# A change to a kernel

A Trainium2 kernel in raw Bass. Each change is traced through the code before it is run; then its result is given, and at the end why.

## The inputs

From the reference program:

~~~python
D_MODEL = 1024
BATCH = 1
SEQ = 512
DEPTH = 2
GRID_W = 64
CTX_LEN = 256
N_MIXERS = 2
GQA_HEADS = 16
GQA_KV_HEADS = 4
GQA_GROUP = GQA_HEADS // GQA_KV_HEADS
GQA_HEAD_DIM = D_MODEL // GQA_HEADS
MLA_HEADS = 16
MLA_Q_RANK = (3 * D_MODEL) // 8
MLA_KV_RANK = D_MODEL // 4
MLA_NOPE_DIM = 64
MLA_ROPE_DIM = 32
MLA_V_DIM = 64
FFN_HIDDEN = 4 * D_MODEL
ROPE_THETA = 10000.0
Q_BLOCK = 128
NORM_EPS = 1e-6
DEEPNORM_ALPHA = (2.0 * DEPTH) ** 0.25
DEEPNORM_BETA = (8.0 * DEPTH) ** -0.25
DEPTH_2 = 1
GLA_HEADS = 4
GLA_DK = D_MODEL // 16
GLA_DV = D_MODEL // 8
GLA_RANK = 16
GLA_GATE_NORM = 16.0
ML_HEADS = 4
ML_DK = D_MODEL // 16
ML_DV = D_MODEL // 8
ML_CONV = 4
S5_GROUP = 16
S5_WIDTH = D_MODEL // 2
S5_GROUPS = S5_WIDTH // S5_GROUP
S5_STATE = 64
S5_DT_MIN = 0.001
S5_DT_MAX = 0.1
CHUNK = 64
FFN_HIDDEN_2 = ((8 * D_MODEL + 767) // 768) * 256
N_BRANCH = 3
RMS_EPS = 1e-6
IN_DIM = sum(IN_SIZES)
_drawn_inputs = setup_inputs
def setup_inputs(seed=0):
    out = dict(first_inputs(seed))
    for name, value in second_inputs(seed + 1).items():
        if name != "x":
            out[name + "_2"] = value
    return out
def setup_inputs(seed=0):
    import zlib
    import numpy as np
    out = dict(_drawn_inputs(seed))
    spreads = {}
    factors = {'gqa_q_norm': 8.0,
     'gqa_k_norm': 8.0,
     'mla_q_norm': 8.0,
     'mla_kv_norm': 8.0,
     'ml_conv_b_2': 2.891,
     'ml_i_b_2': 5.979,
     's5_lam_re_2': 200.0,
     's5_glu_b_2': 38.403,
     'branch_gate_b_2': 8.0,
     's5_lam_im_2': 34.496,
     's5_log_step_2': 44.32,
     's5_b_re_2': 48.704,
     's5_b_im_2': 45.248,
     's5_c_re_2': 45.128,
     's5_c_im_2': 47.688}
    for name, (base, spread) in spreads.items():
        noise = np.random.default_rng([zlib.crc32(name.encode()), seed]).standard_normal(out[name].shape)
        drawn = base * np.exp(spread * noise) if base else spread * noise
        out[name] = jnp.asarray(drawn.astype(out[name].dtype))
    for name, factor in factors.items():
        out[name] = (out[name] * factor).astype(out[name].dtype)
    return out
~~~

## The kernel

This version passes the check below. Parts that the changes do not touch are left out, as marked.

~~~python
import itertools
from contextlib import ExitStack
import numpy as np
import concourse.bass as bass
from concourse import mybir
F32 = mybir.dt.float32
I8 = mybir.dt.uint8
BF = mybir.dt.bfloat16
I32 = mybir.dt.int32
ALU = mybir.AluOpType
ACT = mybir.ActivationFunctionType
AX = mybir.AxisListType
MUL, ADD, SUB, MAX, MIN = ALU.mult, ALU.add, ALU.subtract, ALU.max, ALU.min
COPY, IDENT, SQUARE, EXP, LN, SIGM, RELU = (ACT.Copy, ACT.Identity, ACT.Square, ACT.Exp, ACT.Ln, ACT.Sigmoid, ACT.Relu)
# ... lines 15 to 20 left out
class Done:
    counting = True
    def __init__(self, sem, by=1):
        self.sem, self.by, self.at = sem, by, {}
        self.again()
    def again(self):
        self.n, self.seen = 0, {}
    def mark(self, *names):
        self.n += self.by
        for name in names:
            self.at[name] = self.n
        return self.by
    def wait_ge(self, e, *names):
        v = max(self.at.get(name, 0) for name in names) if names else self.n
        assert Done.counting or all(name in self.at for name in names), names
        if v > self.seen.get(id(e), 0):
            self.seen[id(e)] = v
            e.wait_ge(self.sem, v)
class Counting:
    def then_inc(self, *_):
        return self
# ... lines 42 to 99 left out
def build(nc, a, out):
    ctx = ExitStack()
    with ctx:
        dones = []
        def done(name, by=1):
            dones.append(Done(ctx.enter_context(nc.semaphore(name)), by))
            return dones[-1]
        pe, ac, dv, po = done("pe_done"), done("act_done"), done("dve_done"), done("pool_done")
# ... lines 108 to 118 left out
        def sb(name, shape, dt=F32):
            return ctx.enter_context(nc.sbuf_tensor(name, shape, dt))
# ... lines 121 to 125 left out
        GT = sb("GT", [128, 4, 512])
# ... lines 127 to 130 left out
        STATS = sb("STAT", [128, 1280])
# ... lines 132 to 134 left out
        PS = ctx.enter_context(nc.psum_tensor("PS", [128, 8, 512], F32))
# ... lines 136 to 160 left out
        rings = {"dense": singles(*range(6)), "five": singles(*range(5)), "small": singles(6, 7), "side": singles(7), "side5": singles(5),
                 "S": [(0, 1), (2, 3)], "T": singles(4, 5), "T3": singles(4, 5, 7), "O": singles(6), "O2": singles(7), "columns": singles(0), "first": singles(2, 3), "x": singles(4, 5, 6, 7),
                 "last": singles(*range(8)), "mix": singles(*range(5)), "mix0": singles(0), "mix2": singles(0, 1), "mixs": singles(1, 2, 3, 4), "mixh": singles(3, 1, 2, 0), "mix4": singles(4), "mix3": singles(2, 3, 4), "s5": singles(5, 6), "s5y": singles(7)}
        turn_of, used_by, bank_of = {}, {}, {}
        def bank(e, ring, name):
            i = turn_of.get(ring, 0)
            turn_of[ring] = i + 1
            place = rings[ring][i % len(rings[ring])]
            for b in place:
                old = ("free", used_by.get(b))
                for reader in (ac, dv):
                    if old in reader.at:
                        reader.wait_ge(e, old)
                used_by[b] = name
            bank_of[name] = place[0]
            return bank_of[name]
        def at(name, n, off=0):
            return PS[:, :, :].rearrange("p a b -> p (a b)")[:, bank_of[name] * 512 + off:bank_of[name] * 512 + off + n]
# ... lines 179 to 266 left out
        def sums(e, tag, src, units, nks, rhs, segs, then=None, whole=False, ring="dense", first=0, front=None):
# ... lines 268 to 305 left out
        def through(tag, i=0, c=0):
# ... lines 307 to 363 left out
        def setup_sp(e):
# ... lines 365 to 381 left out
            e.dma_start(EB[:, 0:1024].rearrange("p (a n) -> p a n", n=512), a["k_turn"][0:2].rearrange("a p n -> p a n")).then_inc(at_turn[0].sem, at_turn[0].mark("gqa"))
# ... lines 383 to 418 left out
        def one_more(e, bias, n, name):
            scales = bias.rearrange("p (a b) -> p a b", b=24)[:, :, 8:8 + n]
            e.tensor_scalar(scales, scales, 1.0, None, ADD).then_inc(dv.sem, dv.mark(("bias", name)))
        def setup_dve(e):
# ... lines 423 to 428 left out
            e.tensor_copy(SM[:, 0:128], ps(bank_of["first columns"], 128)).then_inc(dv.sem, dv.mark("first columns", ("free", "first columns")))
# ... lines 430 to 433 left out
            ac.wait_ge(e, "exp c")
            e.tensor_scalar(sx, sx, 1.0, None, ADD).then_inc(dv.sem, dv.mark())
            dv.wait_ge(e)
            e.reciprocal(sx, sx).then_inc(dv.sem, dv.mark())
# ... lines 438 to 447 left out
        def silu_act(e):
            dv.wait_ge(e, "sx")
            e.activation(sx, sx, EXP, scale=-1.0).then_inc(ac.sem, ac.mark("exp c"))
# ... lines 451 to 458 left out
        def ada_pe(e, name, t, ring="side"):
# ... lines 460 to 466 left out
                m = e.matmul(ps(bank_of[name, "sums", g], 512, slice(32 * j, 32 * j + 32)), SIL[:, pair, k, :], v[:, 0, j * 512:(j + 1) * 512], start=k == 0, stop=k == 7)
            m.then_inc(pe.sem, pe.mark(("w", w), *([(name, "sums", g)] if k == 7 else [])))
        def ada_act(e, name, g):
            pe.wait_ge(e, (name, "sums", g))
# ... lines 471 to 473 left out
            e.activation(MROWS, ps(bank_of[name, "sums", g]), COPY).then_inc(ac.sem, ac.mark((name, "rows", g), ("free", (name, "sums", g))))
        def ada_turn_pe(e, name, g, ring="side"):
# ... lines 476 to 480 left out
        def ada_dve(e, name, g):
            _, nv, _, bias, dst = mods[name]
# ... lines 483 to 486 left out
            dv.wait_ge(e, ("bias", name))
            e.tensor_tensor(o, x, y, ADD).then_inc(dv.sem, dv.mark((name, "mods", g), ("free", ("turned", name, g))))
        def first_mods_pe(e, pair, h):
# ... lines 490 to 494 left out
            o = ps(bank_of["ada0", "sums", 0])[:, 128 * pair:128 * pair + 128]
# ... lines 496 to 499 left out
            if h:
                m.then_inc(pe.sem, pe.mark(("ada0", "sums", 0, pair), *([("ada0", "sums", 0)] if pair == 3 else [])))
        def first_turn_pe(e, pair):
            if pair == 0:
                bank(e, "first", ("turned", "ada0", 0))
            ac.wait_ge(e, ("ada0", "rows", 0, pair))
            c = slice(128 * pair, 128 * pair + 128)
            e.transpose(ps(bank_of["turned", "ada0", 0])[:, c], MROWS[:, c], ident).then_inc(pe.sem, pe.mark(("turned", "ada0", 0, pair), *([("turned", "ada0", 0)] if pair == 3 else [])))
        def first_rows_act(e, pair):
            pe.wait_ge(e, ("ada0", "sums", 0, pair))
            c = slice(128 * pair, 128 * pair + 128)
            e.activation(MROWS[:, c], ps(bank_of["ada0", "sums", 0])[:, c], COPY).then_inc(ac.sem, ac.mark(("ada0", "rows", 0, pair), *([("free", ("ada0", "sums", 0))] if pair == 3 else [])))
        def first_mods_dve(e, pair):
# ... lines 513 to 515 left out
            pe.wait_ge(e, ("turned", "ada0", 0, pair))
            dv.wait_ge(e, ("bias", "ada0"))
            e.tensor_tensor(o, x, y, ADD).then_inc(dv.sem, dv.mark(("ada0", "mods", 0, pair), *([("free", ("turned", "ada0", 0))] if pair == 3 else [])))
        BESIDE = {"wo0": ([("ada0", t) for t in range(16, 24)], 2, 4, "side5")}
        def beside_sum(stage, n):
            if stage not in BESIDE:
                return None, None
            ts, per, sums, _ = BESIDE[stage]
            unit, r = divmod(n, sums)
# ... lines 525 to 571 left out
        def summed_act(e, r):
            pe.wait_ge(e, ("summed", r), ("round turned", r - 1) if r else ("turned", "ada0", 2))
# ... lines 574 to 580 left out
        def round_dve(e, r):
            name, g, chunks, nv = ROUNDS[r]
            _, _, _, bias, dst = mods[name]
            nc_, c0 = len(chunks), 16 * g + 4 * chunks[0]
            pe.wait_ge(e, ("round turned", r))
            dv.wait_ge(e, ("bias", name))
# ... lines 587 to 617 left out
        def latent_act(e, pair):
            for f in (2 * pair, 2 * pair + 1):
                A, B = mod_ab(0, 0, f, 0)
                (ac if f < 4 else dv).wait_ge(e, *X_READY[f, 0])
                dv.wait_ge(e, ("ada0", "mods", 0, pair))
                e.activation(hseg(f, 0)[0], seg(X, f, 0), IDENT, scale=A, bias=B).then_inc(ac.sem, ac.mark(("h0", "in", f, 0)))
        def context_act(e, pair):
            for f in (2 * pair, 2 * pair + 1):
                A, B = mod_ab(0, 0, f, 1)
                (ac if f < 4 else dv).wait_ge(e, *X_READY[f, 1])
                dv.wait_ge(e, ("ada0", "mods", 0, pair))
                e.activation(hseg(f, 1)[0], seg(X, f, 1), IDENT, scale=A, bias=B).then_inc(ac.sem, ac.mark())
                e.activation(MYC[f], seg(X, f, 1), IDENT, scale=A, bias=B).then_inc(ac.sem, ac.mark(("y", "in", f, 1), ("h0", "in", f, 1)))
        def latent_dve(e, pair):
            for f in (2 * pair, 2 * pair + 1):
# ... lines 633 to 635 left out
                dv.wait_ge(e, ("ada0", "mods", 0, pair))
# ... lines 637 to 703 left out
        V_ = arena2(12288, 6, 260)
        VH = [V_[:, i, :, :].rearrange("p a (h n) -> p a h n", n=65) for i in range(2)]
# ... lines 706 to 783 left out
        def q_moves_sp(e):
            moves = iter(range(16))
            for last, n in ((("ada0", 9), 2), (("ada0", 10), 1), (("ada0", 11), 3), (("ada0", 12), 1), (("ada0", 13), 3),
                            (("ada0", 14), 1), (("ada0", 15), 3), (("v", 0, 0), 2)):
# ... lines 788 to 810 left out
        def qkv_act(e):
            def first(u):
                key, s = QU[u]
                raw, sq, n = qkv_bufs(u)
                if u == 16:
                    ada_act(e, "ada0", 1)
# ... lines 817 to 825 left out
            def second(u):
                raw, sq, n = qkv_bufs(u)
                pe.wait_ge(e, ("head", u))
                e.activation(sq, ps(bank_of["head", u], n), LN, bias=epsc, scale=1.0 / 64).then_inc(ac.sem, ac.mark(("free", ("head", u))))
                ac.wait_ge(e)
                e.activation(sq, sq, EXP, scale=-0.5).then_inc(ac.sem, ac.mark(("rstd", u)))
# ... lines 832 to 841 left out
            def v(j):
                pe.wait_ge(e, ("v", j))
                e.activation(VH[0][:, j, :, 0:64], ps(bank_of["v", j], 256).rearrange("p (h n) -> p h n", n=64), COPY).then_inc(ac.sem, ac.mark(("v0", j)))
            qkv_steps(first, second, third, v, beside)
        def qkv_dve(e):
# ... lines 847 to 854 left out
            def beside(u):
                if u % 4 == 1 and u < NQ:
                    low_halves(e, next_tiles("qkv", QU[u][0] // 2))
                if u == 17:
                    ada_dve(e, "ada0", 1)
# ... lines 860 to 864 left out
            def third(u):
                key, s = QU[u]
                raw, sq, n = qkv_bufs(u)
                if s == 0:
                    if u == 0:
                        at_turn[0].wait_ge(e, "gqa")
# ... lines 871 to 882 left out
                e.tensor_tensor(k_at(2 * mk + 1, s, HI)[1], raw[HI], k_at(2 * mk + 1, s, HI)[0], SUB).then_inc(dv.sem, dv.mark())
                dv.wait_ge(e)
                for h in range(2):
                    e.tensor_copy(k_at(2 * mk, s, HI)[h], k_at(2 * mk, s, LO)[h]).then_inc(dv.sem, dv.mark())
                    e.tensor_copy(k_at(2 * mk + 1, s, LO)[h], k_at(2 * mk + 1, s, HI)[h]).then_inc(dv.sem, dv.mark(("k", u)))
            def v(j):
                ac.wait_ge(e, ("v0", j))
# ... lines 890 to 898 stand in the diff
                raw, sq, n = qkv_bufs(u)
                if s == 0:
                    pe.wait_ge(e, ("swap", u))
                    e.tensor_tensor(raw, raw, TURN[:, 0, :], MUL).then_inc(po.sem, po.mark(("cos", u)))
                if key < 8:
                    ac.wait_ge(e, ("q0", u))
                    e.tensor_tensor(q_halves(u)[1], raw, q_halves(u)[0], SUB).then_inc(po.sem, po.mark(("q low", u)))
        class Pass:
# ... lines 907 to 913 stand in the diff
                g, i = divmod(r, 4 * self.nq)
                return 4 * g + i % 4, i // 4
            def sums(self, r, n=1):
# ... lines 917 to 923 stand in the diff
                return [H[:, i, h // 2:h // 2 + 2, o:o + 128] for i in range(2)]
        class Attention:
            def __init__(self, tag, order, P, PT):
                self.tag, self.order, self.P, self.PT = tag, order, P, PT
                self.n = len(order)
                self.steps = self.n + 7
            def scores_at(self, u):
                return at(("S", self.tag, u), self.order[u][0].keys[1])
            def p(self, u):
                return self.P[u % 3][:, 0:self.order[u][0].keys[1]]
            def pt(self, u, i):
                a_, b_ = self.order[u][0].parts[i]
                return [self.PT[u % 3][:, j, a_:b_, :] for j in range(2)]
            def turned_at(self, u, i):
                a_, b_ = self.order[u][0].parts[i]
                return at(("T", self.tag, u, i), (b_ - a_) * 128).rearrange("p (k n) -> p k n", n=128)
            def largest(self, u):
                return SM[:, 684 + u % 4:685 + u % 4]
            def last_part(self, u):
                return len(self.order[u][0].parts) - 1
            def group_at(self, u):
                if 0 <= u < self.n and self.order[u][1] % 4 == 3:
                    A, r = self.order[u]
                    return A, r // 4
        def attention_pe(e, Q):
            t = Q.tag
            def scores(u):
                A, r = Q.order[u]
                h, j = A.unit(r)
                q, k = A.q(e, h, A.qtiles[j]), A.k(e, h)
                bank(e, "S", ("S", t, u))
                k0, n = A.keys
                for c0, c1 in [(0, 512), (512, n)] if n > 512 else [(0, n)]:
                    o, x = at(("S", t, u), c1 - c0, c0), [x[:, k0 + c0:k0 + c1] for x in k]
                    if A.stacked:
                        e.matmul(o, q, x[0], start=True, stop=False)
                        m = e.matmul(o, q, x[1], start=False, stop=True)
                    else:
                        m = mm3(e, o, q, x, True, True)
                m.then_inc(pe.sem, pe.mark(("S", t, u)))
            def turn(u):
# ... lines 965 to 986 stand in the diff
                m.then_inc(pe.sem, pe.mark(("OT", A.tag, g)))
            for i in range(Q.steps):
                if i < Q.n:
                    scores(i)
                if 0 <= i - 2 < Q.n:
                    turn(i - 2)
                if 0 <= i - 3 < Q.n:
# ... lines 994 to 999 stand in the diff
            def exponent(u):
                A, r = Q.order[u]
# ... lines 1002 to 1010 stand in the diff
            def high(u):
                for i in range(len(Q.order[u][0].parts)):
                    if u > 2:
                        pe.wait_ge(e, ("W", t, u - 3))
                    pe.wait_ge(e, ("T", t, u, i))
                    e.activation(Q.pt(u, i)[0], Q.turned_at(u, i), COPY).then_inc(ac.sem, ac.mark(("high", t, u, i)))
            def out_high(A, g):
                pe.wait_ge(e, ("OT", A.tag, g))
                e.activation(A.out(g)[0], at(("OT", A.tag, g), 256).rearrange("p (k n) -> p k n", n=128), COPY).then_inc(ac.sem, ac.mark(("out high", A.tag, g)))
            for i in range(Q.steps):
                if 0 <= i - 1 < Q.n:
                    exponent(i - 1)
                if 0 <= i - 2 < Q.n:
                    high(i - 2)
                if i in QUARTERS:
                    pe.wait_ge(e, done)
                    high_quarter(e, QUARTERS[i])
                if whole := Q.group_at(i - 6):
                    out_high(*whole)
        def attention_dve(e, Q):
            t = Q.tag
# ... lines 1032 to 1043 stand in the diff
                e.tensor_tensor(A.OT[g % 2].rearrange("p (h n) -> p h n", n=64), A.O_at(g)[:, :, 0:64], sums.unsqueeze(2).to_broadcast([128, 4, 64]), MUL).then_inc(dv.sem, dv.mark(("out", A.tag, g), ("free", ("O", A.tag, g))))
            def largest(u):
                if u > 3:
                    ac.wait_ge(e, ("exp", t, u - 4))
                pe.wait_ge(e, ("S", t, u))
                e.tensor_reduce(Q.largest(u), Q.scores_at(u), AX.X, MAX, negate=True).then_inc(dv.sem, dv.mark(("max", t, u)))
            def low(u):
                for i in range(len(Q.order[u][0].parts)):
                    hi, lo = Q.pt(u, i)
                    ac.wait_ge(e, ("high", t, u, i))
                    e.tensor_tensor(lo, Q.turned_at(u, i), hi, SUB).then_inc(dv.sem, dv.mark(("low", t, u), ("free", ("T", t, u, i))))
            def out_low(A, g):
                hi, lo = A.out(g)
                ac.wait_ge(e, ("out high", A.tag, g))
                e.tensor_tensor(lo, at(("OT", A.tag, g), 256).rearrange("p (k n) -> p k n", n=128), hi, SUB).then_inc(dv.sem, dv.mark(("o", A.tag, g), ("free", ("OT", A.tag, g))))
            for i in range(Q.steps):
                if whole := Q.group_at(i - 4):
                    divide(i - 4, *whole)
                if i < Q.n:
                    largest(i)
                if 0 <= i - 2 < Q.n:
# ... lines 1065 to 1067 left out
                if whole := Q.group_at(i - 6):
                    out_low(*whole)
        GP = [arena(13848 + i * 768, 768) for i in range(3)]
        GPT = [arena2(9216 + i * 768, 6, 128) for i in range(3)]
        GOT = [arena(16152 + i * 256, 256) for i in range(4)]
        def gqa_q(e, h, j):
            u = QU.index((h // 2, 0 if j < 4 else 1))
            at_q[u % 6].wait_ge(e, ("q", u))
            return q_[:, h % 2, h // 2, j * 128:(j + 1) * 128]
        def gqa_k(e, h):
            i = 8 + h // 8
            dv.wait_ge(e, ("k", QU.index((i, 0))), ("k", QU.index((i, 1))))
            return [k_[:, i, h // 4, :] for i in range(2)]
# ... lines 1081 to 1091 stand in the diff
        SEG_OF = {0: 0, 1: 1, 2: 0, 3: 0}
        def of_tokens(buf, s):
            return buf[:, SEG[s][0]:SEG[s][0] + SEG[s][1]]
        def shift_at(s):
            return of_tokens(STATS, s)
        factor_at = shift_at
        def part_sums_at(s):
            return of_tokens(EB, s)
# ... lines 1100 to 1113 left out
        def out_sums_pe(e, tag, src, nks, rhs, segs, ring="dense"):
            P, ns = PARTS[segs], len(segs)
            n_ = iter(range(6 * ns + 2 * len(P)))
            def shift(s):
                b = bank(e, ring, ("shift", tag, s))
# ... lines 1119 to 1129 left out
            def late(p):
                bank(e, "small", ("mean", tag, p))
                bank(e, ring, ("mean square", tag, p))
                dv.wait_ge(e, "halves")
                ac.wait_ge(e, ("part sums", tag, SEG_OF[p]))
                e.matmul(at(("mean", tag, p), 256), SUMS_OF[0], part_sums_at(p), start=True, stop=False)
                dv.wait_ge(e, ("xs", tag, 6, p))
                e.matmul(at(("mean", tag, p), 256), mat["mean"], seg(X, 6, p), start=False, stop=False)
                e.matmul(at(("mean square", tag, p), 256), SUMS_OF[1], part_sums_at(p), start=True, stop=False)
                ac.wait_ge(e, ("sq", tag, 6, p))
                e.matmul(at(("mean square", tag, p), 256), mat["mean"], square_at(6, p, segs), start=False, stop=False).then_inc(pe.sem, pe.mark(("late", tag, p)))
            def final(p):
                dv.wait_ge(e, ("xs", tag, 7, p))
                e.matmul(at(("mean", tag, p), 256), mat["mean"], seg(X, 7, p), start=False, stop=True).then_inc(pe.sem, pe.mark(("mean", tag, p)))
                ac.wait_ge(e, ("sq", tag, 7, p))
                e.matmul(at(("mean square", tag, p), 256), mat["mean"], square_at(7, p, segs), start=False, stop=True).then_inc(pe.sem, pe.mark(("mean square", tag, p)))
# ... lines 1146 to 1153 left out
            linear(e, tag, src, OUT[:3], nks, rhs, segs, then, ring=ring, front=lambda e, i, c: weighed_pe(e, tag, (i, c)))
            c0, nc_, ms = OUT[3]
            k0, kt = 0, sum(nks)
            for c, nk in enumerate(nks):
                w, hi, lo = tile(e, (tag, 3, c), src[k0 * 128:(k0 + nk) * 128, c0:c0 + nc_], nk, nc_)
                weighed_pe(e, tag, (3, c))
                for i, p in enumerate(P):
                    for key, off, M in ms:
                        if k0 == 0:
                            bank(e, ring, (tag, key, p))
# ... lines 1164 to 1166 left out
                        if (key, p) == (7, P[-1]):
# ... lines 1168 to 1179 left out
        def first_sums_pe(e, tag, src, unit, segs, before, beside, ring="dense"):
            c0, nc_, ms = unit
            w, hi, lo = tile(e, (tag, 0, 0), src[:, c0:c0 + nc_], 8, nc_)
            beside()
            for p in PARTS[segs]:
                s = SEG_OF[p]
                o = 256 if p == 3 else 0
                if p != 3:
                    for key, _, _ in ms:
                        bank(e, ring, (tag, key, s))
                for k in range(8):
                    dv.wait_ge(e, ("h", before, k, p))
                    for key, off, M in ms:
                        m = mm3(e, at((tag, key, s), 256, o), (hi[:, k, off:off + M], lo[:, k, off:off + M]), hseg(k, p), k == 0, k == 7)
                        if k == 7 and p != 2:
                            m.then_inc(pe.sem, pe.mark((tag, key, s), *([("w", w)] if (key, p) == (ms[-1][0], PARTS[segs][-1]) else [])))
        def out_sums_act(e, tag, nks, segs, mod, following, old):
            P, last = PARTS[segs], len(nks) - 1
# ... lines 1198 to 1204 left out
            def part_sums(s):
# ... lines 1206 to 1208 left out
                e.activation(part_sums_at(s), ps(bank_of["two", tag, s], SEG[s][1]), COPY, scale=1.0 / 32).then_inc(ac.sem, ac.mark(("part sums", tag, s), ("free", ("two", tag, s))))
            def high(f, p):
                B = col(f"ln1{SEG_OF[p]}", 8)[:, f:f + 1]
                dv.wait_ge(e, ("hx", tag, f, p))
                e.activation(hseg(f, p)[0], normed_at(f, p, segs), IDENT, bias=B).then_inc(ac.sem, ac.mark(("h0", tag, f, p)))
# ... lines 1214 to 1234 left out
            for i, p in enumerate(P):
                pe.wait_ge(e, ("mean", tag, p))
                e.activation(mean_at(p), at(("mean", tag, p), 256), COPY).then_inc(ac.sem, ac.mark(("mean", tag, p)))
                e.activation(factor_at(p), at(("mean", tag, p), 256), SQUARE).then_inc(ac.sem, ac.mark(("mean sq", tag, p), ("free", ("mean", tag, p))))
                dv.wait_ge(e, ("variance", tag, p))
                e.activation(factor_at(p), factor_at(p), LN, bias=epsa if tag == "wo0" else epsc).then_inc(ac.sem, ac.mark())
                ac.wait_ge(e)
                e.activation(factor_at(p), factor_at(p), EXP, scale=-0.5).then_inc(ac.sem, ac.mark(("factor", tag, p)))
# ... lines 1243 to 1254 left out
        def out_sums_dve(e, tag, nks, segs, i, j, x_by, ln, mod, following):
            P, last = PARTS[segs], len(nks) - 1
# ... lines 1257 to 1280 left out
            def scaled(f, p):
# ... lines 1282 to 1284 left out
                if mod:
                    if m > 3:
                        dv.wait_ge(e, ("h", tag, (m - 4) % 8, P[(m - 4) // 8]))
# ... lines 1288 to 1327 left out
            for n, p in enumerate(P):
# ... lines 1329 to 1331 left out
                e.tensor_tensor(factor_at(p), at(("mean square", tag, p), 256), factor_at(p), SUB).then_inc(dv.sem, dv.mark(("variance", tag, p), ("free", ("mean square", tag, p))))
# ... lines 1333 to 1428 left out
        def tables_dve(e):
# ... lines 1430 to 1503 left out
            e.reciprocal(F_, F_).then_inc(dv.sem, dv.mark())
# ... lines 1505 to 1567 left out
        MPT = [arena2(20480 + i * 768, 6, 128) for i in range(3)]
        MOT = [arena(22784 + i * 256, 256) for i in range(2)]
        MP = [GT[:, :, :].rearrange("p a b -> p (a b)")[:, i * 768:(i + 1) * 768] for i in range(2)] + [STATS[:, 0:768]]
# ... lines 1571 to 1595 left out
        def mla_in_pe(e):
            WI = a["mla_w_in"][0]
            def square(n):
# ... lines 1599 to 1603 left out
                e.matmul(ps(bank_of["rms", name], SEG[s][1]), mat["ones"], RT[n % 2][:, 0:SEG[s][1]], start=(name, m, s) == mine[0], stop=(name, m, s) == mine[-1]).then_inc(pe.sem, pe.mark(("rms", n)))
# ... lines 1605 to 1613 left out
        def root_act(e, name):
# ... lines 1615 to 1617 left out
            e.activation(STAT[o][:, 0:w], ps(bank_of["rms", name], w), LN, bias=epsc, scale=1.0 / count).then_inc(ac.sem, ac.mark(("free", ("rms", name))))
            ac.wait_ge(e)
            e.activation(STAT[o][:, 0:w], STAT[o][:, 0:w], EXP, scale=-0.5).then_inc(ac.sem, ac.mark(("rstd", name)))
# ... lines 1621 to 1649 left out
        def mla_in_dve(e):
# ... lines 1651 to 1663 left out
            at_turn[1].wait_ge(e, "mla")
# ... lines 1665 to 1671 left out
        def mla_in_pool(e):
            at_table.wait_ge(e, ("table", 15))
            dv.wait_ge(e, ("centred", "w20", 7, 1))
            e.dma_start(TURN, a["k_turn"][2:4].rearrange("a p n -> p a n")).then_inc(at_turn[1].sem, at_turn[1].mark("mla"))
            dv.wait_ge(e, ("h", "w20", 7, 1))
            zeros_pool(e, AR[:, 0:12288], 384)
            at_turn[1].wait_ge(e, "mla")
# ... lines 1679 to 1754 left out
        def heads_pe(e):
# ... lines 1756 to 1760 left out
            kn = sums(e, "kn", a["mla_w_ukv"][0], KN, [2], ckv_of, (0, 1))
# ... lines 1762 to 1766 left out
            for n, (j, b) in enumerate(UV):
                bank(e, "dense", ("uv", j, b))
                for k in range(2):
                    dv.wait_ge(e, ("cb", 3 + k, j // 4))
                    m = mm3(e, at(("uv", j, b), 512), [ckvb[:, i, k, j * 128:(j + 1) * 128] for i in range(2)], [x[:, k, 512 * b:512 * b + 512] for x in (hi, lo)], k == 0, k == 1)
# ... lines 1772 to 1845 left out
        def mla_q(e, h, j):
            at_qpe[h // 4].wait_ge(e, "qpe")
            po.wait_ge(e, "zeros")
            dv.wait_ge(e, ("mq", h))
            return [qT[:, i, h, j * 128:(j + 1) * 128] for i in range(2)]
        def mla_k(e, h):
            at_kpe.wait_ge(e, "kpe")
            dv.wait_ge(e, ("mk", h, 0), ("mk", h, 1))
            return [kT[:, i, h, :] for i in range(2)]
# ... lines 1855 to 1861 stand in the diff
            attention_pe(e, MLA)
        def mla_act(e):
            heads_act(e)
            for m in range(4):
                at_qpe[m].wait_ge(e, "qpe")
            dv.wait_ge(e, ("mv", 5, 1))
            attention_act(e, MLA, ("uv", 5, 1))
        def mla_dve(e):
            heads_dve(e)
            attention_dve(e, MLA)
# ... lines 1872 to 1876 left out
        def wo1_pe(e):
            out_sums_pe(e, "wo1", a["mla_w_o"][0], [8], o_of([LAYER2]), (0,))
# ... lines 1879 to 1919 left out
        def rms_mod_pe(e, tag, T, parts=(0,)):
            for i, p in enumerate(parts):
                b = bank(e, "small", ("ms", tag, p))
                for f in range(8):
                    ac.wait_ge(e, ("msq", tag, f, p))
                    n = SEG[p][1]
                    e.matmul(ps(b, n), mat["ones"], T[(8 * i + f) % len(T)][:, 0:n], start=f == 0, stop=f == 7).then_inc(pe.sem, pe.mark(("ms", tag, 8 * i + f)))
        def rms_mod_act(e, tag, T, j, x_from, parts=(0,), bias=None):
            for i, p in enumerate(parts):
                for f in range(8):
                    m, n = 8 * i + f, SEG[p][1]
                    if m >= len(T):
                        pe.wait_ge(e, ("ms", tag, m - len(T)))
                    for q, name in x_from(f, p):
                        q.wait_ge(e, name)
                    if bias is None:
                        e.activation(T[m % len(T)][:, 0:n], seg(X, f, p), SQUARE).then_inc(ac.sem, ac.mark(("msq", tag, f, p)))
                    else:
                        e.activation(T[m % len(T)][:, 0:n], seg(X, f, p), SQUARE, bias=bias[:, f:f + 1]).then_inc(ac.sem, ac.mark(("msq", tag, f, p)))
            for i, p in enumerate(parts):
                pe.wait_ge(e, ("ms", tag, 8 * i + 7))
                e.activation(of_tokens(STAT[0], p), ps(bank_of["ms", tag, p], SEG[p][1]), LN, bias=epsc, scale=1.0 / 1024).then_inc(ac.sem, ac.mark(("free", ("ms", tag, p))))
                ac.wait_ge(e)
                e.activation(of_tokens(STAT[0], p), of_tokens(STAT[0], p), EXP, scale=-0.5).then_inc(ac.sem, ac.mark(("rstd", tag)))
            for f in range(8):
                dv.wait_ge(e, ("hx", tag, f))
                e.activation(hseg(f, 0)[0], T[f % len(T)], IDENT, bias=MOD2[:, 3 * j * 8 + f:3 * j * 8 + f + 1]).then_inc(ac.sem, ac.mark(("h0", tag, f)))
        def rms_mod_dve(e, tag, T, w, j):
# ... lines 1948 to 1952 left out
            def scale(f):
                if f >= len(T):
                    dv.wait_ge(e, ("h", tag, f - len(T), 0))
                e.scalar_tensor_tensor(out=T[f % len(T)], in0=seg(X, f, 0), scalar=G[:, f:f + 1], in1=STAT[0], op0=MUL, op1=MUL).then_inc(dv.sem, dv.mark(("hx", tag, f)))
            scale(0)
            for f in range(8):
# ... lines 1959 to 1963 left out
                e.scalar_tensor_tensor(out=h1, in0=T[f % len(T)], scalar=MOD2[:, 3 * j * 8 + f:3 * j * 8 + f + 1], in1=h0, op0=ADD, op1=SUB).then_inc(dv.sem, dv.mark(("h", tag, f, 0)))
# ... lines 1965 to 1972 left out
        def y_square_pe(e, n):
# ... lines 1974 to 1977 left out
            e.matmul(ps(bank_of["ms", "wout", 3], 256), mat["ones"], half_of(YSQ[f], 3), start=n == 0, stop=n == 7).then_inc(pe.sem, pe.mark(*([("ysq sum", 3)] if n == 7 else [])))
        def x_square_pe(e, f, p):
# ... lines 1980 to 1982 left out
            e.matmul(ps(bank_of["ms", "ffn", p], 256), mat["ones"], half_of(XSQ[f], p), start=f == 0, stop=f == 7).then_inc(pe.sem, pe.mark(*([("xsq sum", p)] if f == 7 else [])))
        def wout_pe(e):
# ... lines 1985 to 2004 left out
            for n, f in enumerate(OUT_ORDER[3]):
                out_sum(f, 3)
                if n == 0:
                    bank(e, "small", ("ms", "wout", 2))
                    dv.wait_ge(e, "y squares")
                    e.matmul(ps(bank_of["ms", "wout", 2], 256), mat["ones"], YSUM, start=True, stop=True).then_inc(pe.sem, pe.mark(("ysq sum", 2)))
# ... lines 2011 to 2014 left out
        def wout_act(e):
# ... lines 2016 to 2020 left out
            def root(name, stat, done, p):
                pe.wait_ge(e, (done, p))
                e.activation(half_of(stat, p), ps(bank_of["ms", name, p], 256), LN, bias=epsc, scale=1.0 / 1024).then_inc(ac.sem, ac.mark(("free", ("ms", name, p))))
                ac.wait_ge(e)
                e.activation(half_of(stat, p), half_of(stat, p), EXP, scale=-0.5).then_inc(ac.sem, ac.mark(("rstd", name, p)))
# ... lines 2026 to 2028 left out
            def h_high(f, p):
                dv.wait_ge(e, ("hx", "ffn", f, p))
                e.activation(hseg(f, p)[0], half_of(YSQ[f], p), IDENT, bias=MOD2[:, 24 + f:25 + f]).then_inc(ac.sem, ac.mark(("h0", "ffn", f, p)))
# ... lines 2032 to 2206 left out
                    e.tensor_tensor(m4, p0, si, MUL).then_inc(dv.sem, dv.mark(("free", ("bu", r, 0))))
                    pe.wait_ge(e, ("bu", r, 1))
                    e.tensor_tensor(m2, p1, si, MUL).then_inc(dv.sem, dv.mark(("s5 m", r, 0)))
                    e.tensor_tensor(m3, p1, co, MUL).then_inc(dv.sem, dv.mark(("s5 m", r, 1), ("free", ("bu", r, 1))))
# ... lines 2211 to 2293 left out
        def token_major_pe(e, tag, c, src, then, ring="mix"):
# ... lines 2295 to 2324 left out
        def mix_sums(e, tag, ring="mix"):
# ... lines 2326 to 2367 left out
        def ogs_pe(e, hd, ring="mix3"):
            b = bank(e, ring, ("ogs", hd))
            ac.wait_ge(e, ("ogsq", hd))
            e.matmul(ps(b), mat["ones"], TM[3 + hd % 3], start=True, stop=True).then_inc(pe.sem, pe.mark(("ogs", hd)))
# ... lines 2372 to 2484 left out
        def log_sigmoid_act(e, name, y, rows):
            dv.wait_ge(e, (name, "abs"))
            e.activation(y, y, EXP, scale=-1.0).then_inc(ac.sem, ac.mark())
            ac.wait_ge(e)
            e.activation(y, y, LN, bias=onec[rows, :]).then_inc(ac.sem, ac.mark((name, "log")))
# ... lines 2490 to 2499 left out
            e.activation(dst, ps(bank_of[tag, m, 0]), COPY, scale=scale).then_inc(ac.sem, ac.mark((tag, m), ("free", (tag, m, 0))))
# ... lines 2501 to 2503 left out
            e.activation(dst, ps(bank_of[tag, c, j], 256).rearrange("p (h n) -> p h n", n=128), COPY).then_inc(ac.sem, ac.mark((name, c, j), ("free", (tag, c, j))))
# ... lines 2505 to 2509 left out
        def exp_act(e, n):
            if LEVELS[n][1]:
                dv.wait_ge(e, ("ex in", n))
                e.activation(EX, EX, EXP, scale=1.0 / 16).then_inc(ac.sem, ac.mark(("ex", n)))
# ... lines 2514 to 2522 left out
        def og_norm_act(e, hd):
            x = TM[3 + hd % 3]
            pe.wait_ge(e, ("ogs", hd))
            e.activation(x, ps(bank_of["ogs", hd]), LN, bias=epsc, scale=1.0 / 128).then_inc(ac.sem, ac.mark(("free", ("ogs", hd))))
            ac.wait_ge(e)
            e.activation(x, x, EXP, scale=-0.5).then_inc(ac.sem, ac.mark(("og rstd", hd)))
# ... lines 2529 to 2552 left out
        def z_act(e, bi, m):
# ... lines 2554 to 2560 left out
            e.activation(dst, ps(bank_of[f"z{bi}{m // 2}", m, 0]), SIGM, bias=bgb[:, bi * 8 + m:bi * 8 + m + 1]).then_inc(ac.sem, ac.mark(("z", bi, m), ("free", (f"z{bi}{m // 2}", m, 0))))
        def ml_act(e, i, step):
            for s in range(3):
                dv.wait_ge(e, ("d", i))
                e.activation(SD[:, s, 128 * s + 128:512], PS[:, bank_of["M", i], 128 * s + 128:512], EXP, bias=acol[:, 4 * s + i:4 * s + i + 1], scale=-1.0).then_inc(ac.sem, ac.mark(("free", ("M", i))))
            e.activation(SDD, SDD, EXP, scale=-1.0).then_inc(ac.sem, ac.mark(("w", i)))
# ... lines 2567 to 2593 left out
        def mix_act(e):
# ... lines 2595 to 2606 left out
            e.activation(EMv, EMv, EXP, scale=-1.0).then_inc(ac.sem, ac.mark("em"))
# ... lines 2608 to 2654 left out
            for m in range(4):
# ... lines 2656 to 2659 left out
                e.activation(GLU[m], ps(bank_of["glu", m, 0]), SIGM, bias=glub[:, m:m + 1]).then_inc(ac.sem, ac.mark(("glu sig", m), ("free", ("glu", m, 0))))
# ... lines 2661 to 2740 left out
        def ml_dve(e, i, step):
# ... lines 2742 to 2777 left out
            e.reciprocal(rcol, rcol).then_inc(dv.sem, dv.mark())
            dv.wait_ge(e)
            for half, j0, j1, x, den, r in blocks:
                e.tensor_tensor(out[:, j0:j1, :], x[:, :, 0:128], r.unsqueeze(2).to_broadcast([128, j1 - j0, 128]), MUL).then_inc(dv.sem, dv.mark(("h ml", i), ("free", ("num", i, half))))
# ... lines 2782 to 2809 left out
            e.tensor_scalar(FV, ps(g, 512, RF), ib[RF, :], None, ADD).then_inc(dv.sem, dv.mark(("free", "gates")))
# ... lines 2811 to 2842 left out
            e.memset(mv.rearrange("p s (h n) -> p s h n", n=129)[:, :, :, 128], 1.0).then_inc(dv.sem, dv.mark("ones"))
# ... lines 2844 to 3054 left out
                    e.matmul(ps(b), mat["ones"], GT[:, GROW[m], :], start=True, stop=True).then_inc(pe.sem, pe.mark(("gains", GROW[m])))
# ... lines 3056 to 3252 left out
        nth.update(pe=0, act=0, dve=0, sp=0)
# ... lines 3254 to 3283 left out
~~~

## The check

Each version is built for the chip and then run in the instruction-level simulator with its race detector on. The run must end, and the outputs must be finite and agree with the reference within bounds. A version can fail by a data race, a semaphore race, a deadlock, NaN or inf, wrong values, a read of memory that it has not written, or a refusal by the build. The simulator fills memory that was never written with NaN and refuses most reads of bytes that still belong to an earlier tile.

## Change 1, to the kernel above

~~~diff
--- before.py
+++ after.py
@@ -890,9 +890,6 @@
                 e.tensor_tensor(VH[1][:, j, :, 0:64], ps(bank_of["v", j], 256).rearrange("p (h n) -> p h n", n=64), VH[0][:, j, :, 0:64], SUB).then_inc(dv.sem, dv.mark(("vv", j), ("free", ("v", j))))
             qkv_steps(first, second, third, v, beside)
         def qkv_pool(e):
-            pe.wait_ge(e, ("ada0", "sums", 0))
-            e.memset(VH[0][:, :, :, 64:65], 1.0).then_inc(po.sem, po.mark())
-            e.memset(VH[1][:, :, :, 64:65], 0.0).then_inc(po.sem, po.mark("v ones"))
             at_turn[0].wait_ge(e, "gqa")
             for u in range(NQ):
                 key, s = QU[u]
@@ -907,7 +904,7 @@
             def __init__(self, tag, qtiles, keys, OT, q, k, v, O, sums, stacked):
                 self.tag, self.qtiles, self.keys, self.OT = tag, qtiles, keys, OT
                 self.q, self.k, self.v, self.O, self.sums0 = q, k, v, O, sums
-                self.stacked, self.width = stacked, 65 if stacked else 64
+                self.stacked, self.width = stacked, 64
                 self.nq, self.nk = len(qtiles), keys[1] // 128
                 self.parts = [(0, 3), (3, 6)] if self.nk == 6 else [(0, self.nk)]
             def unit(self, r):
@@ -917,7 +914,7 @@
                 o = self.sums0 + r % 8
                 return SM[:, o:o + n]
             def O_at(self, g):
-                return at(("O", self.tag, g), 4 * self.width).rearrange("p (h n) -> p h n", n=self.width)
+                return at(("O", self.tag, g), 256, self.O).rearrange("p (h n) -> p h n", n=64)
             def out(self, g):
                 h, j = self.unit(4 * g)
                 o = self.qtiles[j] * 128
@@ -965,22 +962,28 @@
                 A, _ = Q.order[u]
                 ac.wait_ge(e, ("exp", t, u))
                 for i, (a_, b_) in enumerate(A.parts):
-                    bank(e, "T", ("T", t, u, i))
+                    bank(e, "T3", ("T", t, u, i))
                     for k in range(a_, b_):
                         m = e.transpose(at(("T", t, u, i), 128, (k - a_) * 128), Q.p(u)[:, k * 128:(k + 1) * 128], ident)
                     m.then_inc(pe.sem, pe.mark(("T", t, u, i)))
+            def place_out(A, g):
+                if g == 0 and A is Q.order[0][0]:
+                    bank(e, "O", ("O", A.tag, 0))
+                bank_of["O", A.tag, g] = rings["O"][0][0]
+                if g:
+                    dv.wait_ge(e, ("free", ("O", A.tag, g - 1)))
             def weigh(u):
                 A, r = Q.order[u]
                 h, j = A.unit(r)
                 if r % 4 == 0:
-                    bank(e, A.O, ("O", A.tag, r // 4))
-                o = at(("O", A.tag, r // 4), A.width, A.width * (r % 4))
+                    place_out(A, r // 4)
+                o = at(("O", A.tag, r // 4), 64, A.O + 64 * (r % 4))
                 dv.wait_ge(e, ("low", t, u))
                 for k in range(A.nk):
                     m = mm3(e, o, [Q.PT[u % 3][:, i, k, :] for i in range(2)], A.v(e, k, h), k == 0, k == A.nk - 1)
                 m.then_inc(pe.sem, pe.mark(("W", t, u), *([("O", A.tag, r // 4)] if r % 4 == 3 else [])))
             def out_turn(A, g):
-                bank(e, "T", ("OT", A.tag, g))
+                bank(e, "T3", ("OT", A.tag, g))
                 dv.wait_ge(e, ("out", A.tag, g))
                 for k in range(2):
                     m = e.transpose(at(("OT", A.tag, g), 128, k * 128), A.OT[g % 2][:, k * 128:(k + 1) * 128], ident)
@@ -994,6 +997,8 @@
                     weigh(i - 3)
                 if whole := Q.group_at(i - 6):
                     out_turn(*whole)
+            A, r = Q.order[-1]
+            used_by[rings["O"][0][0]] = ("O", A.tag, r // 4)
         QUARTERS = {6 + 4 * q: q for q in range(4)}
         def attention_act(e, Q, done):
             t = Q.tag
@@ -1002,9 +1007,6 @@
                 if u > 2:
                     pe.wait_ge(e, ("T", t, u - 3, Q.last_part(u - 3)))
                 dv.wait_ge(e, ("max", t, u))
-                if A.stacked:
-                    e.activation(Q.p(u), Q.scores_at(u), EXP, bias=Q.largest(u)).then_inc(ac.sem, ac.mark(("exp", t, u), ("free", ("S", t, u))))
-                    return
                 if r > 7:
                     dv.wait_ge(e, ("out", A.tag, r // 4 - 2))
                 e.activation(Q.p(u), Q.scores_at(u), EXP, bias=Q.largest(u), accum_out=A.sums(r)).then_inc(ac.sem, ac.mark(("exp", t, u), ("free", ("S", t, u))))
@@ -1032,12 +1034,8 @@
             def divide(u, A, g):
                 sums = A.sums(4 * g, 4)
                 ac.wait_ge(e, ("exp", t, u))
-                if A.stacked:
-                    pe.wait_ge(e, ("O", A.tag, g))
-                    e.reciprocal(sums, A.O_at(g)[:, :, 64]).then_inc(dv.sem, dv.mark())
-                else:
-                    e.reciprocal(sums, sums).then_inc(dv.sem, dv.mark())
-                    pe.wait_ge(e, ("O", A.tag, g))
+                e.reciprocal(sums, sums).then_inc(dv.sem, dv.mark())
+                pe.wait_ge(e, ("O", A.tag, g))
                 if g > 1:
                     pe.wait_ge(e, ("OT", A.tag, g - 2))
                 dv.wait_ge(e)
@@ -1081,11 +1079,10 @@
         def gqa_v(base):
             def v(e, k, h):
                 dv.wait_ge(e, ("vv", base + k))
-                po.wait_ge(e, "v ones")
-                return [VH[i][:, base + k, h // 4, :] for i in range(2)]
+                return [VH[i][:, base + k, h // 4, 0:64] for i in range(2)]
             return v
-        LATENT = Pass("lat", [0, 1, 2, 3], (0, 768), GOT[0:2], gqa_q, gqa_k, gqa_v(0), "O", 688, True)
-        CONTEXT = Pass("ctx", [4, 5], (512, 256), GOT[2:4], gqa_q, gqa_k, gqa_v(4), "O2", 696, True)
+        LATENT = Pass("lat", [0, 1, 2, 3], (0, 768), GOT[0:2], gqa_q, gqa_k, gqa_v(0), 0, 688, True)
+        CONTEXT = Pass("ctx", [4, 5], (512, 256), GOT[2:4], gqa_q, gqa_k, gqa_v(4), 256, 696, True)
         GQA = Attention("gqa", [unit for r in range(32) for unit in ((LATENT, 2 * r), (LATENT, 2 * r + 1), (CONTEXT, r))], GP, GPT)
         OUT = columns_of(0, 8)
         PARTS = {(0, 1): (2, 3, 1), (0,): (2, 3)}
@@ -1855,7 +1852,7 @@
         def mla_v(e, k, h):
             dv.wait_ge(e, ("mv", k, h // 8))
             return [v_of(k, i, h) for i in range(2)]
-        LAYER2 = Pass("mla", [0, 1, 2, 3], (0, 768), MOT, mla_q, mla_k, mla_v, "O", 688, False)
+        LAYER2 = Pass("mla", [0, 1, 2, 3], (0, 768), MOT, mla_q, mla_k, mla_v, 0, 688, False)
         MLA = Attention("mla", [(LAYER2, r) for r in range(64)], MP, MPT)
         def mla_pe(e):
             heads_pe(e)
~~~

### Trace

1. Hunks, in order:
 - `qkv_pool` loses a PE wait and the two memsets of column 64 of `VH`, with the mark `"v ones"`.
 - `Pass.width` is 64 for every pass. `O_at` reads 256 columns at offset `self.O`.
 - `turn` and `out_turn` take banks from `"T3"` (4, 5, 7) in place of `"T"` (4, 5).
 - `place_out` puts every O group in bank 6, LATENT at columns 0-255, CONTEXT at 256-511.
 - `used_by` of bank 6 is set by hand after the loop.
 - The stacked branches of `exponent` and `divide` go, so row sums come from `accum_out` into `SM`.
 - `gqa_v` returns columns 0:64 without the Pool wait. The Pass constructors pass 0, 256 and 0 as `O`.

2. Pool removal. Does anything still use column 64? The printed readers were `O_at(g)[:, :, 64]` and the 65-wide `gqa_v`, and both are gone. `VH[..., 0:64]` is written by ACT (`("v0", j)`) and DVE (`("vv", j)`), and `gqa_v` waits for `"vv"`, which follows `"v0"`. The unwritten column is never read. The printed waits on `"v ones"` are gone too.

3. The removed `pe.wait_ge(e, ("ada0", "sums", 0))` protected the memsets. The remaining Pool work is gated by itself: `at_turn[0].wait_ge(e, "gqa")`, `("swap", u)` before `raw`, and `("q0", u)` before the low half, whose high half ACT has already written. No remaining Pool write leans on the lost wait in the printed lines.

4. Row sums. LATENT has 64 rows and sums at 688 + r % 8, so 688-695. CONTEXT has 32 rows at 696-703. `largest` uses 684-687. No overlap. For r = 8, ACT waits `("out", tag, 0)`, which follows the reciprocal and multiply of group 0. For r = 63 it waits group 13, whose slots 4-7 are the ones reused. `divide` waits `("exp", t, u)` with u the group's last unit. ACT is strict FIFO, so its counted marks cover the other three rows. The reciprocal increments DVE's semaphore and `dv.wait_ge(e)` precedes its use. Writer and reader are ordered.

5. Does the sum still match the weights? `accum_out` adds the exponentials over the full key width, which is 768 or 256, the same values that `P` holds. The stacked score path with two matmuls is unchanged. Values agree.

6. Bank offsets. CONTEXT row r % 4 = 3 writes at 256 + 192, ending at 512, exactly the 2 KiB bank. LATENT ends at 256. `mm3` gets 64-wide moving operands and a 64-wide output. Legal.

7. Accumulation bits: does CONTEXT's `start` spoil LATENT's sums? The Trainium skill's PSUM page says a first matmul clears bits, not data, over the whole bank. Each `weigh(u)` runs k = 0 through nk - 1 consecutively, and nothing else targets bank 6 between them. Every group is closed before the next opens. A later clear leaves finished data alone, and no later matmul accumulates on it.

8. First use of bank 6. At u = 0, A is LATENT, g = 0, so `bank(e, "O", ...)` waits for the previous user. CONTEXT's first weigh is u = 2, later on PE, so the same wait covers it. For g > 0 the wait on `("free", ("O", tag, g-1))` protects the same columns. For LATENT g = 1, u = 6: DVE divides group 0 (u = 4) at its step 8 and PE weighs 6 at step 9. DVE's step 8 needs W(4), issued at PE step 7. No cycle.

9. Last trips. LATENT r = 63 is u = 94, CONTEXT r = 31 is u = 95. The hand-set entry is `("O", "ctx", 7)`, whose free mark follows LATENT group 15's on DVE. A later bank 6 user waits for both. For MLA the entry is `("O", "mla", 15)`. Closed.

10. `"T3"`: a LATENT step takes two banks and possibly one for OT, three at most, so no step waits on itself. A reused bank waits for the `low` or `out_low` of an earlier allocation: T(i-1) at PE step i+1 may need T(i-2), freed by DVE at its step i, before that step's `out_low`. OT of step i is freed in DVE step i after ACT's `out_high`. Neither needs a later PE step. Bank 7's former user is found through `used_by`. No deadlock.

11. Bank sharing between PE and DVE. LATENT group 0 ends at u = 4, weighed at PE step 7. DVE divides it at step 8, reading bank 6 columns 0-255. PE at step 8 runs `weigh(5)`, CONTEXT r = 1, at columns 320-383. It waits on `("low", t, 5)`, issued at DVE step 7, before the divide. Nothing orders the two accesses. Their bytes are disjoint, yet the PSUM page calls the same bank and quadrant a collision on hardware. The middle group g = 7 (u = 46, then 47) repeats this.

12. Does the check count disjoint columns of one bank? The kernel that passes offers evidence: `first_turn_pe(pair)` takes its bank only for pair 0 and transposes pair 1 into columns 128-255 after an ACT wait, while `first_mods_dve(0)` reads columns 0-127 of that bank. In `first_rows_act` itself, ACT's rows of pair 1 wait only for PE's sums. The call order is left out, so this is strong but incomplete: the detector appears to judge by bytes there. The exposure stays as the main risk.

13. Weighing. Values, slots, waits and bank frees hold. The riskiest access is `weigh(5)` beside `divide` of LATENT group 0 in bank 6. Its bytes are kept apart by `A.O + 64 * (r % 4)`, and same-column reuse by the wait on `("free", ("O", A.tag, g - 1))`. If the check does treat a shared bank as a conflict, the failure would be a race. The forecast is a pass.

Verdict before the run: it passes the check (chance of passing: 77 in 100).

### Result

The version failed with a data race.

~~~text
PsumBankConflict: PSUM bank conflict (core 0): DVE READ(PS) and the earlier PE WRITE(PS) both use PSUM bank 6, partitions 0-31, and nothing orders them: the earlier instruction is PE instruction #1022 and engine DVE is only synchronized with PE instructions through #1008.
Prior Instruction I-1192 :  PE Matmult out=[dt.float32@PS_set+3392:[[4096, 128], [1, 64]]] in=[dt.bfloat16@AR_set+25876:[[49152, 128], [1, 64]], dt.bfloat16@AR_set+22400:[[49152, 128], [1, 128]]] start_tensor_calc=False stop_tensor_calc=True tile_size=(128, 128) tile_position=(0, 0)  update:S[pe_done]++1
Current Instruction I-20807 : DVE TensorTensor wait:S[dve_done]>=160 out=[dt.float32@AR_set+16152:[[24576, 128], [1, 256]]] in=[dt.float32@PS_set+3072:[[4096, 128], [1, 256]], dt.float32@SM_set+688:[[704, 128], [1, 4], [0, 64]]] op=AluOpType.mult  update:S[dve_done]++1
~~~

## Trying a fix

Step 11 found this fault: PE write at column 3392 = 6 * 512 + 320 is `weigh(5)`; #1009 to #1022 are `scores(8)`, `turn(6)` and `weigh(5)` (2 + 6 + 6), past #1008, W(4), which DVE's `divide` awaited. Different passes need bank-wide order, so `weigh` must await the preceding unit's divide.

~~~diff
--- before.py
+++ after.py
@@ -979,4 +979,6 @@
                     place_out(A, r // 4)
                 o = at(("O", A.tag, r // 4), 64, A.O + 64 * (r % 4))
+                if whole := Q.group_at(u - 1):
+                    dv.wait_ge(e, ("free", ("O", whole[0].tag, whole[1])))
                 dv.wait_ge(e, ("low", t, u))
                 for k in range(A.nk):
~~~

Only `weigh(u + 1)` can overlap `divide(u)`: `weigh(u + 2)` already waits for a `low` that DVE issues after that divide. The new wait covers LATENT and CONTEXT groups alike. `divide(u)` needs PE only through `weigh(u)` and earlier output transposes, so no cycle appears. The remaining risk is a later fault hidden by this stop, in the three-bank `"T3"` rotation or in a left-out use of bank 6 or 7. Chance of passing: 85 in 100.

The patched version passed the check.

The pass confirms that one wait on the preceding unit's divide removes the conflict; the patched version was not run on a chip. It is a cure: `weigh(u + 1)` gives up its overlap with `divide(u)`, as one shared bank requires. The last 6 of the count, which needs `mm3`, and the place of `low` rest on left-out lines. "needs PE only through" omits the DVE work queued ahead, such as `largest(u + 3)`; PE issues what that work needs before `weigh(u + 1)`.

## Why change 1 failed

The deciding rule is the message's own, and the Trainium skill's PSUM page agrees: two engines may not use one bank and quadrant at once, whatever the columns. Before the change, `"O": singles(6)` and `"O2": singles(7)` kept the two passes in different banks. On a chip the run would go wrong if the accesses overlap: that page reports PSUM_COLLISION, status 1004 and wrong read data (not run here).

The trace in hindsight. Step 11 found the pair, noted that "Nothing orders the two accesses" and cited the bank rule. Step 12 then set it aside: "the detector appears to judge by bytes there". It inferred this from `first_turn_pe` and `first_mods_dve`, assuming that their accesses are unordered in the passing kernel, though it admitted that the call order is not printed. A pass there shows no byte rule. The call order on which the ordering of those accesses rests is not in print.

Step 13 is false where it says that the waits hold: it again relied on `A.O + 64 * (r % 4)` to keep bytes apart, which does not answer a bank conflict. Steps 6, 7 and 8 are sound on extent, accumulation bits and reuse of the same columns, but none orders a CONTEXT write against a LATENT divide, or a LATENT write against a CONTEXT divide. The patched version adds that order and leaves the packing of bank 6 in place.

To carry over. When a change packs two interleaved accumulators into one PSUM bank, check that waits order every two accesses by different engines to the same quadrant of that bank, reads and writes alike. Disjoint columns do not replace that order, and a passing neighbour whose ordering is unseen is no evidence for a byte rule.
